# A change to a kernel

A Trainium2 kernel in Tile. Each change is traced through the code before it is run; then its result is given, and at the end why.

## The inputs

From the reference program:

~~~python
D_MODEL = 1024
BATCH = 1
SEQ = 128
DEPTH = 2
DEC_BATCH = 1
DEC_SEQ = 256
PAST_LEN = 128
GRID_W = 64
HEAD_DIM = 64
SCALE = HEAD_DIM ** -0.5
Q_BLOCK = 128
A_HEADS = 8
A_KV_HEADS = 2
A_WINDOW = 128
A_BLOCK = 128
A_Q = A_HEADS * HEAD_DIM
A_KV = A_KV_HEADS * HEAD_DIM
A_COLS = A_Q + 2 * A_KV
B_HEADS = 8
B_W = B_HEADS * HEAD_DIM
B_COLS = 3 * B_W
NA_ROWS = 8
NA_COLS = 16
NA_COL_BLOCK = 16
NA_COL_SPAN = NA_COL_BLOCK + NA_COLS
C_HEADS = 8
C_WIDTH = C_HEADS * HEAD_DIM
DECAY_RANK = 64
ICLR_RANK = 64
GATE_RANK = 128
C_COLS = 3 * C_WIDTH + 2 * DECAY_RANK + 2 * ICLR_RANK + GATE_RANK
SHIFT_WIDTH = 3
GN_EPS = 64e-5
GATE_COLS = 3 * D_MODEL
IN_COLS = A_COLS + B_COLS + C_COLS + GATE_COLS
D_FF = 2816
N_MOD = 9
ROPE_BASE = 10000.0
LN_EPS = 1e-5
NEG_INF = -1e30
ALPHA = (2 * DEPTH) ** 0.25
BETA = (8 * DEPTH) ** -0.25
kernel_name = 'hybrid_dit_window_natten_rwkv7_step'
~~~

The reference program's inputs, by name, type and shape:

~~~text
x_prompt: float32 [1, 128, 1024]
x_sample: float32 [1, 256, 1024]
cache_attn_k: float32 [1, 2, 128, 2, 64]
cache_attn_v: float32 [1, 2, 128, 2, 64]
cache_na_k: float32 [1, 2, 128, 8, 64]
cache_na_v: float32 [1, 2, 128, 8, 64]
state_rwkv: float32 [1, 2, 2, 8, 64, 64]
c: float32 [1, 1024]
c_ctx: float32 [1024]
w_ada: float32 [2, 1024, 9216]
b_ada: float32 [2, 9216]
ffn1_w_in: float32 [2, 1024, 5632]
ffn1_w_out: float32 [2, 2816, 1024]
ffn2_w_in: float32 [2, 1024, 5632]
ffn2_w_out: float32 [2, 2816, 1024]
w_in: float32 [2, 1024, 7296]
w_shift: float32 [2, 3, 1920]
attn_sink: float32 [2, 8]
na_rpb: float32 [2, 8, 15, 31]
decay_w0: float32 [2, 2, 512]
decay_up: float32 [2, 2, 64, 512]
iclr_a0: float32 [2, 2, 512]
iclr_up: float32 [2, 2, 64, 512]
gate_up: float32 [2, 128, 512]
k_k: float32 [2, 512]
k_a: float32 [2, 512]
r_k: float32 [2, 8, 64]
gn_g: float32 [2, 512]
gn_b: float32 [2, 512]
proj_a: float32 [2, 512, 1024]
proj_b: float32 [2, 512, 1024]
proj_c: float32 [2, 512, 1024]
w_out: float32 [2, 1024, 1024]
ln_g: float32 [2, 3, 1024]
ln_b: float32 [2, 3, 1024]
~~~

## The kernel

This version passes the check below. Parts that the changes do not touch are left out, as marked.

~~~python
from contextlib import ExitStack
from itertools import chain
import numpy as np
import concourse.bass as bass
import concourse.tile as tile
from concourse import mybir
F32 = mybir.dt.float32
F32R = mybir.dt.float32r
AF = mybir.ActivationFunctionType
ALU = mybir.AluOpType
AX = mybir.AxisListType
P = 128
D = 1024
NTOK = 384
NCTX = 128
NLAT = 256
KD = D // P
FF = 2816
NF = FF // P
DEPTH = 2
HD = 64
ALPHA = float((2 * DEPTH) ** 0.25)
LN_EPS = 1e-5
GN_EPS = 64e-5
DECAY = float(np.exp(-0.5))
UNIT = 8
RA = 0.3
OB = 200
OA = 50
SB = range(0,20)
SF = range(0,8,2)
FR = 0.3
PHASE = [0] * 4 + [1] * 3 + [2] * 4 + [3] * 10
RATES = (0.4, 0.2, 0.8, 0.3)
LAT = (0.2, 0.2, 0.0, 0.4)
RS = 2
RP = 7
OC = 100
PIL = 3
GAPS = (2, 1, 2, 0)
NF1 = ((32, 16), (32, 0))
NF2 = ((24, 16), (8, 0))
JF = (4, 7, 7)
JX = (7, 7, 7)
HB = 5
LEAD = 3
ZL = ((), (0, 1), (2, 3), (4, 5, 6, 7))
SIB = 4
ZT = 1
YG = (6, 7)
XG = range(8)
YA = 4
SOON = (4, 6, 8)
AHD = (4,)
HV = (3,)
AB = 6
XP = ('gggggg','nc','nggc','nc','nnnc','nnnpppppppp','nnn','nnnc','cc','c')
WY = (0.5, 0.5, 0.5, 1.5, 1, 1.5, 1, 1)
SCB = 2
LATE = 1
XS = 4
P3V = 0
PNV = 0
A0 = 4
A1 = 16
C_FIRST = ["tw", "al", "k0", "r0", "v0", "k1", "r1", "v1"]
CH = 64
NCH = NTOK // CH
NCC, NCL = NCTX // CH, NLAT // CH
NU = 2 * NCH
STREAMS = ((0, NCTX), (NCTX, NTOK))
GRID_W = 64
A_Q0, A_K0, A_V0 = 0, 512, 640
B_Q0, B_K0, B_V0 = 768, 1280, 1792
C_0 = 2304
C_R, C_K, C_V = C_0, C_0 + 512, C_0 + 1024
C_W, C_A, C_G = C_0 + 1536, C_0 + 1664, C_0 + 1792
G_0 = 4224
def _cols(start):
    return np.arange(start, start + P)
def _a_q_cols(m):
    return np.concatenate([np.arange(HD) + A_Q0 + HD * m, np.arange(HD) + A_Q0 + HD * (m + 4)])
C_ORDER = [C_W, C_A, C_G] + [C_K + P * i for i in range(4)] + [C_R + P * i for i in range(4)] + [C_V + P * i for i in range(4)]
CONST_COLS = {}
def _consts():
    groups = ([], [], [])
    def add(name, a, g=0):
        parts = groups[g]
        a = np.asarray(a, np.float32)
        full = np.zeros((P, a.shape[1]), np.float32)
        full[: a.shape[0]] = a
        CONST_COLS[name] = (sum(p.shape[1] for p in parts), a.shape[1])
        parts.append(full)
# ... lines 94 to 119 left out
    add("cos", np.tile(np.cos(ang), (4, 1)), 1)
    add("sin", np.tile(np.sin(ang), (4, 1)), 1)
# ... lines 122 to 124 left out
    add("gmask", np.tile(np.concatenate([incl, strict], 1), (2, 1)))
# ... lines 126 to 144 left out
    add("one65", np.tile(np.arange(NCH * (CH + 1)) % (CH + 1) == CH, (P, 1)))
# ... lines 146 to 148 left out
CONSTS, CONSTS_A, CONSTS_M = _consts()
VEC = {}
def _vec_layout():
    off = 0
    for name, n in (
        ("b_ada", 72), ("ln_g", 24), ("ln_b", 24), ("w_shift", 45), ("decay_w0", 8), ("iclr_a0", 8),
        ("k_k", 4), ("k_a", 4), ("r_k", 4), ("gn_g", 4), ("gn_b", 4),
    ):
        VEC[name] = (off, n)
        off += n
    return off
NVEC = _vec_layout()
WS_UNITS = DEPTH * (2 * NF * 16 + 2 * NF * 8 + 57 * 8 + 96 + 64) // UNIT
WS_SHAPE = (WS_UNITS, P, UNIT * P)
ADA = [(0, [0, 4, 1, 5]), (0, [2, 6, 3, 7])] + [(l, list(range(g, g + 4))) for l in range(DEPTH) for g in range(0 if l else 8, 36, 4)]
def _layout(inp):
# ... lines 165 to 167 left out
    out["xt"] = np.ascontiguousarray(x.T.reshape(KD, P, NTOK).transpose(1, 0, 2))
    cc = np.stack([f["c_ctx"], f["c"][0]], 1)
    out["cc"] = np.ascontiguousarray(cc.reshape(KD, P, 2).transpose(1, 0, 2))
    wa = f["w_ada"].reshape(DEPTH, KD, P, 36, 256)
    out["wada"] = np.stack([wa[l][:, :, gs].reshape(KD, P, 1024) for l, gs in ADA])
    def col(v):
        return v.reshape(-1, P).T
# ... lines 175 to 203 left out
def _weights(inp, order):
    f = {k: np.asarray(inp[k]) for k in {o[0] for o in order}}
    arows = np.concatenate([_a_q_cols(m) for m in range(4)])
    n = len(order)
    assert n == WS_UNITS * UNIT
    ws = np.empty((WS_UNITS, P, UNIT, P), next(iter(f.values())).dtype)
    for i, (name, l, k, c) in enumerate(order):
        rows = arows[P * k : P * k + P] if name == "proj_a" else np.arange(P * k, P * k + P)
        cols = _a_q_cols(c[1]) if isinstance(c, tuple) else slice(c, c + P)
        ws[i // UNIT, :, i % UNIT] = f[name][l, rows][:, cols]
    return ws.reshape(WS_SHAPE)
OUT_SHAPES = {
# ... lines 216 to 222 left out
def _unlayout(r):
    y = r["yt"].transpose(1, 0, 2).reshape(D, NTOK).T
    yp = np.ascontiguousarray(y[:NCTX])[None]
    ys = np.ascontiguousarray(y[NCTX:])[None]
    def heads(a, n):
        return np.ascontiguousarray(a.reshape(DEPTH, n, HD, P).transpose(0, 3, 1, 2))[None]
    st = r["o_st"].reshape(DEPTH, 2, HD, 4, 2, HD)
    st = np.ascontiguousarray(st.transpose(0, 4, 3, 1, 5, 2).reshape(DEPTH, 2, 8, HD, HD))[None]
    return (yp, ys, heads(r["o_ka"], 2), heads(r["o_va"], 2), heads(r["o_kb"], 8), heads(r["o_vb"], 8), st)
class Engine:
    def __init__(self, engine):
        self.engine, self.last = engine, None
    def __getattr__(self, name):
        f = getattr(self.engine, name)
        def issue(*a, **k):
            self.last = f(*a, **k)
            return self.last
        return issue
def trunk(tc, I, O, order, taps=None, stop=None):
    nc = tc.nc
    PS = bass.MemoryType.PSUM
    es = ExitStack()
    V, S, G, T = Engine(nc.vector), Engine(nc.scalar), Engine(nc.gpsimd), nc.tensor
    def then(*engines):
        st = ExitStack()
        for e in engines or (V, S, G):
            if e.last is not None:
                st.enter_context(tc.issue_after(e.last.ins))
        return st
    taps = taps or {}
    cpool = es.enter_context(tc.tile_pool(name="consts", bufs=1))
    lpool = es.enter_context(tc.tile_pool(name="layer", bufs=1))
    ring = es.enter_context(tc.tile_pool(name="ring", bufs=2))
    act = es.enter_context(tc.tile_pool(name="acts", bufs=1))
    psum = es.enter_context(tc.tile_pool(name="psum", bufs=1, space=PS))
    con = cpool.tile([P, CONSTS.shape[1]], F32, name="con")
    conM = cpool.tile([P, CONSTS_M.shape[1]], F32, name="conM")
    conA = [None]
    def C(name, rows=P):
        o, n = CONST_COLS[name]
        src = conM if name in ("asel", "asel2", "osel") else conA[0] if name in ("rot", "cos", "sin", "maska", "maskb") else con
        return src[:rows, o : o + n]
    def ps(tag, bufs, name="ps"):
        return psum.tile([P, 512], F32, tag=tag, bufs=bufs, name=name)
    def mmp(name="mm"):
        return ps("mm", 3, name)
    def atp(name="at"):
        return ps("at", 3, name)
    def rwp(name="rw"):
        return ps("rw", 2, name)
    class Stream:
        def __init__(self):
            self.unit = 0
            self.left = []
            self.offset, self.parts, self.steady = 1500, 1, True
        def take(self, name, l, col, n, k0=0):
            order.extend((name, l, k, col) for k in range(k0, k0 + n))
            while len(self.left) < n:
                if self.steady:
                    with tc.high_priority(offset=self.offset):
                        self.fetch()
                else:
                    self.fetch(self.offset)
            got, self.left = self.left[:n], self.left[n:]
            return got
        def ahead(self):
            if len(self.left) <= UNIT and self.unit < WS_UNITS:
                self.fetch(self.offset)
        def take_block(self, name, l, k, col):
            return self.take(name, l, col, 1, k)[0]
        def fetch(self, offset=0):
            with tc.high_priority(offset=offset) if offset else ExitStack():
                raw = ring.tile([P, UNIT * P], F32, tag="raw", bufs=3, name="raw")
                nc.sync.dma_start(out=raw, in_=I["ws"][self.unit])
            self.unit += 1
            hi = ring.tile([P, UNIT * P], F32R, tag="hi", bufs=2, name="hi")
            lo = ring.tile([P, UNIT * P], F32R, tag="lo", bufs=2, name="lo")
# ... lines 300 to 306 left out
    def block3(out, w, x, first, last):
        (wh, wl), (xh, xl) = w, x
        T.matmul(out, wh, xh, start=first, stop=False)
        T.matmul(out, wh, xl, start=False, stop=False)
        return T.matmul(out, wl, xh, start=False, stop=last)
    def mm3(out, chunks, xs):
        n = len(chunks)
        for k, (w, x) in enumerate(zip(chunks, xs)):
            block3(out, w, x, k == 0, k == n - 1)
    def mm3_steps(out, chunks, xs, step=2):
        n = len(chunks)
        for k0 in range(0, n, step):
            for k in range(k0, min(n, k0 + step)):
                (wh, wl), (xh, xl) = chunks[k], xs[k]
                T.matmul(out, wh, xh, start=(k == 0), stop=False)
                T.matmul(out, wh, xl, start=False, stop=False)
                T.matmul(out, wl, xh, start=False, stop=(k == n - 1))
            if k < n - 1:
                yield 0.48 * step
    def split(dst_h, dst_l, src, lo_eng):
        S.activation(out=dst_h, in_=src, func=AF.Copy)
        lo_eng.tensor_tensor(out=dst_l, in0=src, in1=dst_h.bitcast(F32), op=ALU.subtract)
    cc = cpool.tile([P, KD, 2], F32, name="cc")
    with tc.high_priority(offset=10000):
        nc.sync.dma_start(out=cc, in_=I["cc"])
    with tc.high_priority(offset=8800):
        nc.sync.dma_start(out=conM, in_=I["constm"])
    with tc.high_priority(offset=100):
        nc.sync.dma_start(out=con, in_=I["consts"])
    cs = cpool.tile([P, KD, 32], F32, name="cs")
    V.memset(cs, 0.0)
    S.activation(out=cs[:, :, 0:2], in_=cc, func=AF.Silu)
    mods, vecs = {}, {}
    def load_vec(l):
        v = lpool.tile([P, NVEC], F32, tag="vec", bufs=2, name=f"vec{l}")
        nc.sync.dma_start(out=v, in_=I["vec"][l])
        vecs[l] = v
        mods[l] = lpool.tile([P, 72, 2], F32, tag="mods", bufs=2, name=f"mods{l}")
    def vcol(l, name):
        o, n = VEC[name]
        return vecs[l][:, o : o + n]
    steps = [(i, k) for i in range(2, len(ADA)) for k in range(KD)]
    ada_acc, due, late = [None], [], []
    def ada_beside(pool, n):
        if n:
            ada_sum(1)
        for _ in range(min(n, len(steps))):
            i, k = steps.pop(0)
            l = ADA[i][0]
            with tc.high_priority(offset=100):
                if l not in mods:
                    load_vec(l)
                w = pool.tile([P, 4 * 256], F32, tag="adaw", bufs=AB, name="adaw")
                nc.sync.dma_start(out=w, in_=I["wada"][i, k])
            if k == 0:
                ada_acc[0] = [pool.tile([P, 4 * 256], F32, tag=f"acc{s}", bufs=2, name="acc") for s in range(2)]
# ... lines 363 to 372 left out
    def ada_sum(age=0):
        for d in due[:]:
            if d[0] and age:
                d[0] -= age
                continue
            due.remove(d)
            _, (l, gs), accs = d
            pa = rwp("ada")
            for s, acc in enumerate(accs):
                for g in range(4):
                    T.matmul(pa[32 * g : 32 * g + 32, :256], C("osel")[:, 32 * s : 32 * s + 32], acc[:, 256 * g : 256 * g + 256], start=(s == 0), stop=(s == 1))
            ada_out(l, gs, pa)
    def ada_out(l, gs, pa):
        ev = lpool.tile([P, 256], F32, tag="adae", bufs=1, name="adae")
        S.activation(out=ev, in_=pa[:, :256], func=AF.Copy)
        late.append((l, gs, ev))
# ... lines 389 to 406 left out
    def mod(l, i, c, s):
        return mods[l][:, i * KD + c, s : s + 1]
    ax = [act.tile([P, NTOK], F32, name=f"ax{c}") for c in range(KD)]
    zs = [tuple(act.tile([P, NTOK + 4], F32R, name=f"{n}{c}") for n in ("zh", "zl")) for c in range(KD)]
    hs = [(zh[:, :NTOK], zl[:, :NTOK]) for zh, zl in zs]
    hh, hl = zip(*hs)
    def tap(name, c, src):
        if name in taps:
            nc.sync.dma_start(out=taps[name][:, c], in_=src)
    class Norm:
        def __init__(self, pool, l, j, gate_i, half, nxt):
            self.pool, self.l, self.j, self.half, self.nxt, self.ht = pool, l, j, half, nxt, {}
            if half:
                g = pool.tile([P, KD, 2], F32, name="gate")
# ... lines 421 to 429 left out
            self.gb = gb = lpool.tile([P, KD, 2, 2], F32, tag="gb", name="gb")
# ... lines 431 to 437 left out
            self.ag = ag = lpool.tile([P, 2, KD], F32, tag="ag", name="ag")
            V.tensor_scalar(out=ag[:, 0, :], in0=lg, scalar1=ALPHA, scalar2=None, op0=ALU.mult)
            V.tensor_scalar(out=ag[:, 1, :], in0=lb, scalar1=ALPHA, scalar2=None, op0=ALU.mult)
        def z(self, c):
            if self.nxt is None:
                return
            zh, zl = zs[c]
            for s, (a, b) in enumerate(STREAMS):
                S.activation(out=zh[:, a:b], in_=ax[c][:, a:b], func=AF.Copy, scale=self.gb[:, c, 0, s : s + 1])
                V.scalar_tensor_tensor(out=zl[:, a:b], in0=ax[c][:, a:b], scalar=self.gb[:, c, 0, s : s + 1], in1=zh[:, a:b].bitcast(F32), op0=ALU.mult, op1=ALU.subtract)
        def add(self, c, po):
            pool = self.pool
            y = ax[c]
            for s, (a, b) in enumerate(STREAMS):
                V.scalar_tensor_tensor(out=y[:, a:b], in0=po[:, a:b], scalar=self.gate[:, c, s : s + 1], in1=y[:, a:b], op0=ALU.mult, op1=ALU.add)
            if c == 0:
                S.activation(out=pool.tile([P, 1], F32, name="warm"), in_=y[:, 0:1], func=AF.Sqrt, scale=0.0, bias=C("leps"))
            if c == 1:
                self.sa = pool.tile([P, NTOK], F32, name="sa")
                G.tensor_tensor(out=self.sa, in0=ax[0], in1=y, op=ALU.add)
            elif c in (2, 3):
                G.tensor_tensor(out=self.sa, in0=self.sa, in1=y, op=ALU.add)
            if c < 4:
                return
            if c == 4:
                V.tensor_tensor(out=y, in0=y, in1=self.mu, op=ALU.subtract)
                self.square(c)
                self.ss = self.sq
                return
            self.square(c)
            for i in ZL[c - 4]:
                with then(*((S, V) if ZT and i < 5 else (S,))):
                    self.z(i)
            if c == 7:
                return
            if c == 5:
                G.tensor_tensor(out=self.sa, in0=ax[4], in1=y, op=ALU.add)
            else:
                G.tensor_tensor(out=self.sa, in0=self.sa, in1=y, op=ALU.add)
            V.tensor_tensor(out=self.ss, in0=self.ss, in1=self.sq, op=ALU.add)
            if c == 6:
                G.tensor_tensor(out=self.ss, in0=self.ss, in1=self.s0, op=ALU.add)
        def pilot(self):
            pm = atp("pilot")
            T.matmul(pm[:, :NTOK], C("invd").to_broadcast([P, P]), self.sa, start=True, stop=True)
            self.mu = self.pool.tile([P, NTOK], F32, name="mu")
# ... lines 484 to 493 left out
        def products(self, chunks, xs, c):
            po = mmp("po")
            for n, _ in enumerate(mm3_steps(po[:, :NTOK], chunks, xs)):
                if n == 1 and c == PIL + 1:
                    self.pilot()
            self.add(c, po)
        def square(self, c, on_pool=False):
            keep = {0: "s0", 4: "ss"}.get(c)
            self.sq = self.pool.tile([P, NTOK], F32, tag=keep or "sq", bufs=1 if keep else 2, name="sq")
            if on_pool:
                G.tensor_tensor(out=self.sq, in0=ax[c], in1=ax[c], op=ALU.mult)
            else:
                S.activation(out=self.sq, in_=ax[c], func=AF.Square)
        def finish(self, head=iter(())):
            pool, l, j = self.pool, self.l, self.j
            def gap(n, after=None):
                with tc.issue_after(after.ins) if after is not None else ExitStack():
                    for _ in range(n):
                        next(head, None)
            gap(GAPS[0])
            st, self.mean = atp("stat"), atp("mean")
            for i, t in enumerate((self.sa, self.ss, ax[7], self.sq)):
                if i == 2:
                    sv = pool.tile([P, 6], F32, name="sv")
# ... lines 518 to 525 left out
            dd = pool.tile([P, 3], F32, name="dd")
# ... lines 527 to 530 left out
            rs = pool.tile([P, 3], F32, name="rs")
# ... lines 532 to 538 left out
            if self.nxt is None:
                cp = pool.tile([P, NTOK], F32, name="rss")
# ... lines 541 to 546 left out
        def centre(self, c0, c1):
            for c in range(c0, c1):
                with then(V):
                    V.tensor_tensor(out=ax[c], in0=ax[c], in1=self.mean[:, :NTOK], op=ALU.subtract)
        def h(self, pool, c):
            self.ht[c] = h = pool.tile([P, NTOK], F32, tag="h", bufs=HB, name="h")
            g1, b1 = self.gb[:, c, 0], self.gb[:, c, 1]
            V.tensor_scalar(out=h[:, :NCTX], in0=ax[c][:, :NCTX], scalar1=g1[:, 0:1], scalar2=b1[:, 0:1], op0=ALU.mult, op1=ALU.add)
            if c in HV:
                V.tensor_scalar(out=h[:, NCTX:], in0=ax[c][:, NCTX:], scalar1=g1[:, 1:2], scalar2=b1[:, 1:2], op0=ALU.mult, op1=ALU.add)
            else:
                S.activation(out=h[:, NCTX:], in_=ax[c][:, NCTX:], func=AF.Identity, scale=g1[:, 1:2], bias=b1[:, 1:2])
        def split(self, c):
            split(hh[c], hl[c], self.ht.pop(c), G)
        def x(self):
            for c in range(KD):
                with then(G):
                    (G if c in XG else V).tensor_scalar(out=ax[c], in0=ax[c], scalar1=self.ag[:, 0, c : c + 1], scalar2=self.ag[:, 1, c : c + 1], op0=ALU.mult, op1=ALU.add)
                tap(f"x{self.l}_{self.j}", c, ax[c])
    class Head:
        def __init__(self, l, tiles, blocks):
            self.l = l
            self.tiles, self.done = {}, 0
            self.steps = self.run((tiles, (mmp, rwp)), iter(blocks))
# ... lines 571 to 588 left out
        def begin(self, pool, norm, job, at, lead=None):
            self.pool = pool
            self.mean, self.rs = (pool.tile([P, NTOK], F32, name=n) for n in ("hmean", "hrs"))
            S.activation(out=self.rs, in_=norm.rs[:, :NTOK], func=AF.Copy)
            S.activation(out=self.mean, in_=norm.mean[:, :NTOK], func=AF.Copy)
            def y(c):
                e, r = (G, self.rs) if c in YG else (V, norm.rs)
                with then(e):
                    e.tensor_tensor(out=ax[c], in0=ax[c], in1=r[:, :NTOK], op=ALU.mult)
            for c in YG:
                y(c)
            def prepare(c):
                if c not in YG:
                    y(c)
                with then(S, V):
                    norm.h(pool, c)
# ... lines 605 to 608 left out
            for c in range(KD):
# ... lines 610 to 615 left out
                if c + YA < KD:
                    prepare(c + YA)
                if c == KD - 1 and lead:
                    lead()
                for n in range(at.count(c)):
                    with then():
                        job()
                    if n == 0 and c == KD - 1:
                        with then(S, V):
                            stream.ahead()
            next(self.steps, None)
        def scaled(self, key, out, scale=1.0):
            pz = self.tiles.pop(key)
            wb = self.pool.tile([P, 4], F32, tag="wb", bufs=2, name="wb")
            V.tensor_scalar(out=wb[:, 0:2], in0=pz[:, NTOK : NTOK + 2], scalar1=-1.0, scalar2=None, op0=ALU.mult)
            V.tensor_scalar(out=wb[:, 2:4], in0=pz[:, NTOK + 2 : NTOK + 4], scalar1=scale, scalar2=None, op0=ALU.mult)
            for s, (a, b) in enumerate(STREAMS):
                V.scalar_tensor_tensor(out=out[:, a:b], in0=self.mean[:, a:b], scalar=wb[:, s : s + 1], in1=pz[:, a:b], op0=ALU.mult, op1=ALU.add)
            V.tensor_tensor(out=out, in0=out, in1=self.rs, op=ALU.mult)
            return [wb[:, 2 + s : 3 + s] for s in range(2)]
        def activation(self, key, out, func=AF.Identity, scale=1.0):
            bias = self.scaled(key, out, scale)
            for (a, b), col in zip(STREAMS, bias):
                S.activation(out=out[:, a:b], in_=out[:, a:b], func=func, scale=scale, bias=col)
    def ffn_head(l, name):
        return Head(l, (mmp, mmp, rwp), [(name + "_w_in", o + P * i) for i in range(3) for o in (0, FF)][:5])
    def mixer_head(l):
        return Head(l, (mmp, mmp, rwp), [("w_in", A_K0), ("w_in", A_V0), ("w_in", ("aq", 0)), ("w_in", G_0), ("w_in", G_0 + P)])
    def gated(i, l, name, pool, xs, head, first):
        tiles = tuple(head[0].tiles) if head else ()
        ka, kg = ((name + "_w_in", o + P * i) for o in (0, FF))
        si = pool.tile([P, NTOK], F32, tag="si", bufs=SIB, name="si")
# ... lines 648 to 661 left out
        if kg in tiles:
            sg = pool.tile([P, NTOK], F32, tag="si", bufs=SIB, name="sg")
# ... lines 664 to 672 left out
        uh = pool.tile([P, NTOK], F32R, name=f"uh{i}")
        ul = pool.tile([P, NTOK], F32R, name=f"ul{i}")
# ... lines 675 to 679 left out
    def ffn(l, name, j, gate_i, nxt, next_head, n, n_out, head=None, first=None):
        first = first or {}
        with ExitStack() as st:
            pool = st.enter_context(tc.tile_pool(name=f"ffn{l}{j}", bufs=1))
            adap = st.enter_context(tc.tile_pool(name=f"ada{l}{j}", bufs=1))
# ... lines 685 to 687 left out
            def lead():
                stream.steady = True
                for i in range(LEAD):
                    key = (name + "_w_in", (FF, 0)[i % 2] + P * (2 + (i + 1) // 2))
                    first[key] = pa = atp("first")
                    mm3(pa[:, :NTOK], stream.take(key[0], l, key[1], KD), hs)
            for i in range(2 * NF):
                if i % 2 == 0 and i // 2 >= A0:
                    upto = min(n, n * (i // 2 - A0 + 1) // A1)
                    ada_beside(adap, upto - done)
                    done = upto
                if i in (2 * A0 - 2, 2 * (A0 + A1)):
                    ada_flush()
                if head and i < 3:
                    if i == 0:
                        head[0].begin(pool, head[1], lambda: next(parts), JF, lead)
                    continue
                next(parts)
                if head and i == 5:
                    head[1].x()
            next(parts, None)
# ... lines 709 to 721 left out
    axd = es.enter_context(tc.tile_pool(name="axd", bufs=1, space=bass.MemoryType.DRAM))
    def mixer(l, nxt, next_head, head):
        spill = axd.tile([P, KD, NTOK], F32, name=f"axd{l}")
        gcd = axd.tile([P, KD, NTOK], F32, name=f"gcd{l}")
        with ExitStack() as st:
            keep = st.enter_context(tc.tile_pool(name=f"keep{l}", bufs=1))
            w = {}
            oa, ob = [], []
            with tc.tile_pool(name=f"att{l}", bufs=1) as pool:
                ca = pool.tile([P, CONSTS_A.shape[1]], F32, name="ca")
# ... lines 732 to 735 left out
            with tc.tile_pool(name=f"rw{l}", bufs=1) as pool:
                stream.offset, stream.parts = 100, 2
                dense[:] = [mixer_fill(l, keep, pool, w, ob, gcd), 0.0]
                def add(cost, until=None):
                    dense[1] += cost
                    while dense[1] > 0 or until is not None and until not in w:
                        with tc.issue_after(rw_last[0].ins):
                            b = next(dense[0], None)
                        if b is None:
                            break
                        dense[1] -= b
                for cost in rwkv_gen(l, pool, keep, w, oc, add):
                    add(cost)
                add(1e9)
                stream.offset, stream.parts = 1500, 1
            with tc.tile_pool(name=f"mo{l}", bufs=1) as pool:
                ms = []
                for m in range(KD):
                    gc = pool.tile([P, NTOK], F32, tag="gc", bufs=4, name="gc")
                    nc.sync.dma_start(out=gc, in_=gcd[:, m])
                    run(project(l, "proj_c", m, gc, oc))
                    mh, ml = (pool.tile([P, NTOK], F32R, name=f"{n}{m}") for n in ("mh", "ml"))
# ... lines 758 to 769 left out
    def gate(l, i, m, th, head=None):
        key = ("w_in", G_0 + D * i + P * m)
        if head is not None and key in head.tiles:
            head.activation(key, th, AF.Tanh, 0.5)
            return
        pz = mmp("pz")
        yield from mm3_steps(pz[:, :NTOK], stream.take(key[0], l, key[1], KD), hs)
        S.activation(out=th, in_=pz[:, :NTOK], func=AF.Tanh, scale=0.5)
        yield 0.96
    def gate_tile(keep):
        return keep.tile([P, NTOK], F32, tag="gate", bufs=2, name="gt")
    def project(l, name, m, th, os):
        pp = mmp("pp")
        yield from mm3_steps(pp[:, :NTOK], stream.take(name, l, P * m, 4), os)
        V.scalar_tensor_tensor(out=th, in0=th, scalar=1.0, in1=pp[:, :NTOK], op0=ALU.add, op1=ALU.mult)
        if th is not ax[m]:
            G.tensor_tensor(out=ax[m], in0=ax[m], in1=th, op=ALU.add)
        yield 0.96
    def run(steps):
        for _ in steps:
            pass
    def front_fill(l, keep, pool, w, oa, need, head):
        conv = conv_gen(l, keep, pool, w, C_FIRST)
        todo = {"g": (1, (gate(l, 0, i, ax[i], head) for i in range(KD))), "p": (0.5, (project(l, "proj_a", i, ax[i], oa) for i in range(KD)))}
        def some(plan):
            for x in plan:
                if x in todo:
                    yield from next(todo[x][1])
                else:
                    for cost in need if x == "n" else conv:
                        if cost == 0:
                            break
                        yield cost
        for plan in XP:
            yield sum(todo[x][0] if x in todo else 1 for x in plan), some(plan)
    def gate_c(l, keep, m, gcd):
        th = gate_tile(keep)
        yield from gate(l, 2, m, th)
        nc.sync.dma_start(out=gcd[:, m], in_=th)
    def mixer_fill(l, keep, pool, w, ob, gcd):
        for m in range(KD):
            if m == 0:
                yield from conv_gen(l, keep, pool, w, ["gl"])
            elif m in (2, 4):
                yield from conv_gen(l, keep, pool, w, [f"{n}{m // 2 + 1}" for n in "krv"])
            th = gate_tile(keep)
            yield from gate(l, 1, m, th)
            yield from project(l, "proj_b", m, th, ob)
        for m in range(KD):
            yield from gate_c(l, keep, m, gcd)
    def softmax(pool, views, nk, sinks):
        n = len(views)
        nm = pool.tile([P, n], F32, tag="nm", bufs=3, name="nm")
        for i, v in enumerate(views):
            V.tensor_reduce(out=nm[:, i : i + 1], in_=v, axis=AX.X, op=ALU.max)
        if sinks is not None:
            if sinks.shape[1] != n:
                sinks = sinks.to_broadcast([P, n])
            V.tensor_tensor(out=nm, in0=nm, in1=sinks, op=ALU.max)
        V.tensor_scalar(out=nm, in0=nm, scalar1=-1.0, scalar2=None, op0=ALU.mult)
        sm = pool.tile([P, n], F32, tag="sm", bufs=3, name="sm")
        pe = pool.tile([P, n, nk], F32, tag=f"pe{nk}", bufs=2, name="pe")
        for i, v in enumerate(views):
            S.activation(out=pe[:, i, :], in_=v, func=AF.Exp, bias=nm[:, i : i + 1], accum_out=sm[:, i : i + 1])
        if sinks is not None:
            V.tensor_tensor(out=nm, in0=nm, in1=sinks, op=ALU.add)
            S.activation(out=nm, in_=nm, func=AF.Exp)
            V.tensor_tensor(out=sm, in0=sm, in1=nm, op=ALU.add)
        V.reciprocal(sm, sm)
# ... lines 839 to 841 left out
    def transposed(pe, nk, pts):
        for i in range(pe.shape[1]):
            pt = rwp("pt")
            for b in range(nk // P):
                att_last[0] = T.transpose(pt[:, b * P : (b + 1) * P], pe[:, i, b * P : (b + 1) * P], C("ident"))
            S.activation(out=pts[i], in_=pt[:, :nk].rearrange("p (b q) -> p b q", q=P), func=AF.Copy)
    def token_major(pool, src, tag):
        pt = rwp("vt")
        for b in range(3):
            T.transpose(pt[:, b * P : (b + 1) * P], src[:, b * P : (b + 1) * P], C("ident"))
        vt = pool.tile([P, 3, P], F32, tag=tag, bufs=2, name=tag)
        S.activation(out=vt, in_=pt[:, :NTOK].rearrange("p (b q) -> p b q", q=P), func=AF.Copy)
        return vt
    def half(e):
        return slice(HD * e, HD * e + HD)
    def key_stack(pool, src, e, bufs):
        kh = pool.tile([P, NTOK], F32R, tag=f"kh{e}", bufs=bufs, name="kh")
        kl = pool.tile([P, NTOK], F32R, tag=f"kl{e}", bufs=bufs, name="kl")
        a, b = half(e), half(1 - e)
        S.activation(out=kh[a], in_=src[a], func=AF.Copy)
        V.tensor_tensor(out=kl[a], in0=src[a], in1=kh[a].bitcast(F32), op=ALU.subtract)
        S.activation(out=kh[b], in_=src[a], func=AF.Copy)
        V.tensor_copy(kl[b], kl[a].bitcast(F32))
        return kh, kl
    def query_stack(pool, src, e):
        q = pool.tile([P, NLAT], F32R, tag=f"qs{e}", bufs=2, name="qs")
        a, b = half(e), half(1 - e)
        S.activation(out=q[a], in_=src[a], func=AF.Copy)
        V.tensor_tensor(out=q[b], in0=src[a], in1=q[a].bitcast(F32), op=ALU.subtract)
        return q
    def heads_pair(pool, q_ctx, q_lat, k_ctx, kst, vt, v_cache, bias, sinks, keep, name, done, backward=False):
# ... lines 873 to 880 left out
        def latent(e):
            views = []
            for t in range(2):
                sl = atp("sl")
                for i in range(2):
                    att_last[0] = T.matmul(sl[:, :NTOK], qs[e][:, t * P : (t + 1) * P], kst[e][i], start=(i == 0), stop=(i == 1))
                bias(sl, e, t)
                views.append(sl[:, :NTOK])
            return softmax(pool, views, NTOK, None if sinks is None else sinks[:, e : e + 1])
        def latent_t(e, pe):
            pt = pool.tile([P, 2, 3, P], F32, tag="ptl", bufs=2, name="ptl")
            transposed(pe, NTOK, [pt[:, 0], pt[:, 1]])
            return pt
        pe0 = latent(0)
        yield
        ptc = pool.tile([P, 2, 1, P], F32, tag="ptc", bufs=2, name="ptc")
# ... lines 897 to 912 left out
        oh = keep.tile([P, NTOK], F32R, tag=f"{name}h", name=f"{name}h")
        ol = keep.tile([P, NTOK], F32R, tag=f"{name}l", name=f"{name}l")
        for a, b in STREAMS:
            src = po[:, a:b]
            if backward and a:
                src = src[:, ::-1]
            split(oh[:, a:b], ol[:, a:b], src, V)
        done.append((oh, ol))
        yield
    def rope(pool, src, dst):
        pr = rwp("rope")
        T.matmul(pr[:, :NLAT], C("rot"), src[:, NCTX:], start=True, stop=True)
        t = pool.tile([P, NLAT], F32, tag="ropet", bufs=2, name="ropet")
        V.tensor_tensor(out=t, in0=pr[:, :NLAT], in1=C("sin"), op=ALU.mult)
        G.tensor_tensor(out=dst, in0=src[:, NCTX:], in1=C("cos"), op=ALU.mult)
        V.tensor_tensor(out=dst, in0=dst, in1=t, op=ALU.add)
    att_last = [None]
    def attention(l, pool, keep, w, oa, ob, head, spill):
# ... lines 931 to 933 left out
        def step(fill):
            now = [f for f in soon if f[0] <= 0]
            for f in soon:
                f[0] -= 1
            with tc.issue_after(att_last[0].ins) if att_last[0] is not None else ExitStack():
                cost = next(fill, None)
                for f in now:
                    soon.remove(f)
                    f[1]()
            return cost
        att_last[0] = None
        head[0].begin(pool, head[1], lambda: next(need), JX)
# ... lines 946 to 954 left out
        def start(m):
            while m not in ready:
                step(fill)
            pairs.append(heads_pair(pool, *ready[m], keep, f"o{m % 4}", oa if m < 4 else ob, m >= 4))
            next(pairs[m])
# ... lines 960 to 963 left out
        for m in range(9):
# ... lines 965 to 967 left out
            for o, part in zip((0, 1, 1, 0, 0, 0, 0, None), WY):
# ... lines 969 to 974 left out
                while debt > 0:
                    cost = step(fill)
                    if cost is None:
                        break
                    debt -= cost
            while step(fill) is not None:
                pass
        while soon:
            step(iter(()))
    def proj(l, col, name):
        pz = mmp(name)
        yield from mm3_steps(pz[:, :NTOK], stream.take("w_in", l, col, KD), hs)
        return pz
    def to_sbuf(l, col, name, out, head, scale=1.0):
        key = ("w_in", col)
        if key in head.tiles:
            head.activation(key, out, scale=scale)
            return
        pz = yield from proj(l, col, name)
        S.activation(out=out, in_=pz[:, :NTOK], func=AF.Copy, scale=scale)
        yield 0.96
    def branch_a(l, pool, ready, soon, head):
        sink = pool.tile([P, 8], F32, name="sink")
        nc.sync.dma_start(out=sink, in_=I["sink"][l].unsqueeze(0).to_broadcast([P, 8]))
        cv = pool.tile([P, P], F32, name="cva")
        nc.sync.dma_start(out=cv, in_=I["cva"][l])
        kr = pool.tile([P, NTOK], F32, tag="kr", bufs=1, name="kr")
        nc.sync.dma_start(out=kr[:, NLAT:], in_=I["cka"][l])
        kx = pool.tile([P, NTOK], F32, name="kx")
        vx = pool.tile([P, NTOK], F32, tag="vx", bufs=1, name="vx")
        kst, vt = [], []
        def keys():
            rope(pool, kx, kr[:, :NLAT])
            kst.extend(key_stack(pool, kr, e, 2) for e in range(2))
        yield from to_sbuf(l, A_K0, "pk", kx, head)
        nc.sync.dma_start(out=O["o_ka"][l], in_=kx[:, :NCTX])
        soon.append([LATE, keys])
        yield 0.0
        yield from to_sbuf(l, A_V0, "pv", vx, head)
        nc.sync.dma_start(out=O["o_va"][l], in_=vx[:, :NCTX])
        soon.append([LATE, lambda: vt.append(token_major(pool, vx, "vt"))])
        yield 0.0
        def bias(sl, e, t):
            a = P if t == 0 else 0
            V.tensor_tensor(out=sl[:, a : a + P], in0=sl[:, a : a + P], in1=C("maska")[:, t * P : (t + 1) * P], op=ALU.add)
        for m in range(4):
            qx = pool.tile([P, NTOK], F32, tag="qx", bufs=2, name="qx")
            yield from to_sbuf(l, ("aq", m), "pq", qx, head, 0.125)
            def queries(m=m, qx=qx):
                qr = pool.tile([P, NLAT], F32, tag="qr", bufs=2, name="qr")
                rope(pool, qx, qr)
                ready[m] = (qx[:, :NCTX], qr, kx[:, :NCTX], kst, vt[0], cv, bias, sink[:, m : m + 5 : 4])
            soon.append([LATE, queries])
            yield 0.0
    def branch_b(l, pool, ready, soon):
        cvb = pool.tile([P, 4, P], F32, name="cvb")
        nc.sync.dma_start(out=cvb, in_=I["cvb"][l].rearrange("p (a b) -> p a b", b=P))
        for m in range(4):
            bm = pool.tile([P, 2, 2, 4, GRID_W], F32, tag="bm", bufs=2, name="bm")
# ... lines 1034 to 1044 left out
            kr = pool.tile([P, NTOK], F32, tag="kr", bufs=1, name="krb")
            nc.sync.dma_start(out=kr[:, NLAT:], in_=I["ckb"][l][:, m])
            pz = yield from proj(l, B_K0 + P * m, "pkb")
            kc = pool.tile([P, NCTX], F32, tag="kc", bufs=2, name="kc")
            S.activation(out=kc, in_=pz[:, :NCTX], func=AF.Copy)
# ... lines 1050 to 1053 left out
            yield 0.0
            pz = yield from proj(l, B_V0 + P * m, "pvb")
            vx = pool.tile([P, NTOK], F32, tag="vx", bufs=1, name="vxb")
            S.activation(out=vx, in_=pz[:, :NTOK], func=AF.Copy)
# ... lines 1058 to 1061 left out
            yield 0.0
            pz = yield from proj(l, B_Q0 + P * m, "pqb")
            qx = pool.tile([P, NTOK], F32, tag="qx", bufs=2, name="qxb")
            S.activation(out=qx[:, :NCTX], in_=pz[:, :NCTX], func=AF.Copy, scale=0.125)
            S.activation(out=qx[:, NCTX:], in_=pz[:, NCTX:NTOK][:, ::-1], func=AF.Copy, scale=0.125)
            def bias(sl, e, t, bv=bv):
                V.tensor_tensor(out=sl[:, :NLAT], in0=sl[:, :NLAT], in1=bv[:, 2 * t + e, :], op=ALU.add)
# ... lines 1069 to 1071 left out
    C_INDEX = {n: i for i, n in enumerate(["tw", "al", "gl"] + [f"{x}{i}" for x in "krv" for i in range(4)])}
    def conv_gen(l, keep, pool, w, names):
        wsh = vcol(l, "w_shift")
        late = []
        for nm in names:
            i = C_INDEX[nm]
            pz = mmp("pc")
            for n, cost in enumerate(mm3_steps(pz[:, :NTOK], stream.take("w_in", l, C_ORDER[i], KD), hs)):
                if n == 1 and late:
                    late.pop()()
                yield cost
            o = keep.tile([P, NTOK], F32, tag=("r" if nm[0] == "r" else nm), bufs=(2 if nm[0] == "r" else 1), name=nm)
            S.activation(out=o, in_=pz[:, :NTOK], func=AF.Copy, scale=wsh[:, 3 * i + 1 : 3 * i + 2])
            for a, b in STREAMS:
                V.scalar_tensor_tensor(out=o[:, a + 1 : b], in0=pz[:, a : b - 1], scalar=wsh[:, 3 * i : 3 * i + 1], in1=o[:, a + 1 : b], op0=ALU.mult, op1=ALU.add)
                V.scalar_tensor_tensor(out=o[:, a : b - 1], in0=pz[:, a + 1 : b], scalar=wsh[:, 3 * i + 2 : 3 * i + 3], in1=o[:, a : b - 1], op0=ALU.mult, op1=ALU.add)
            w[nm] = o
            if nm == "tw":
                S.activation(out=o, in_=o, func=AF.Tanh)
            elif nm == "gl":
                S.activation(out=o, in_=o, func=AF.Tanh, scale=0.5)
                V.tensor_scalar(out=o, in0=o, scalar1=0.5, scalar2=0.5, op0=ALU.mult, op1=ALU.add)
            elif nm[0] == "k":
                p = int(nm[1])
                sq = gate_tile(keep)
                S.activation(out=sq, in_=o, func=AF.Square, scale=vcol(l, "k_k")[:, p : p + 1])
                def norms(p=p, sq=sq):
                    pss = mmp("kss")
                    head_sums(pss, sq)
                    w[f"rn{p}"] = rn = keep.tile([P, 6], F32, name=f"rn{p}")
                    S.activation(out=rn, in_=pss[:, 0:6], func=AF.Sqrt)
                    V.tensor_scalar(out=rn, in0=rn, scalar1=1e-12, scalar2=None, op0=ALU.max)
                    V.reciprocal(rn, rn)
                late.append(norms)
            elif nm == "al":
                ka = keep.tile([P, 2, 4], F32, name="ka2")
                V.tensor_scalar(out=ka[:, 0], in0=vcol(l, "k_a"), scalar1=0.5, scalar2=None, op0=ALU.mult)
                V.tensor_scalar(out=ka[:, 1], in0=vcol(l, "k_a"), scalar1=-0.5, scalar2=1.0, op0=ALU.mult, op1=ALU.add)
                w["ka"] = ka
                hb = keep.tile([P, 2, 8], F32, name="hb")
                V.tensor_scalar(out=hb[:, 0], in0=vcol(l, "decay_w0"), scalar1=0.5, scalar2=None, op0=ALU.mult)
                V.tensor_scalar(out=hb[:, 1], in0=vcol(l, "iclr_a0"), scalar1=0.5, scalar2=None, op0=ALU.mult)
                w["hb"] = hb
            yield 0.96
            yield 0.0
    def head_sums(out, sq):
        for b in range(3):
            T.matmul(out[:, 2 * b : 2 * b + 2], sq[:, b * P : (b + 1) * P], C("sel"), start=True, stop=True)
    def head_spread(pool, rn):
        rb = pool.tile([P, 3, 2, HD], F32, tag="rb", bufs=1, name="rb")
        V.tensor_copy(rb, rn.rearrange("p (b e) -> p b e", e=2).unsqueeze(3).to_broadcast([P, 3, 2, HD]))
        pe = rwp("spread")
        for b in range(3):
            rtr(pe[:, b * P : (b + 1) * P], rb[:, b].rearrange("p e f -> p (e f)"))
        return pe[:, :NTOK]
    def rev(ap, d):
        return ap[:, ::-1] if d else ap
    rw_last = [None]
    dense = [None, 0.0]
    rate = [FR]
    def beside(k, m, n):
        dense[1] += rate[0] * max(n / 600 / (4 if m <= 32 else 2 if m + k <= P else 1), 0.055)
        while dense[1] > 0 and dense[0] is not None:
            with tc.issue_after(rw_last[0].ins):
                b = next(dense[0], None)
            if b is None:
                return
            dense[1] -= b
    def rmm(out, lhs, rhs, **k):
        rw_last[0] = T.matmul(out, lhs, rhs, **k)
        beside(lhs.shape[0], int(np.prod(lhs.shape[1:])), int(np.prod(rhs.shape[1:])))
    def rtr(out, src):
        rw_last[0] = T.transpose(out, src, C("ident"))
        beside(P, P, P)
    def chunk_ids(d, j):
        return (j, NCC + j) if d == 0 else (NCL + j, j)
    def idx_slice(t, d, j, both):
        a, b = chunk_ids(d, j)
        if not both:
            return t[:, b : b + 1]
        if a < b:
            return t[:, a : b + 1 : b - a]
        return t[:, a : (b - 1 if b else None) : b - a]
    def quad(d, h):
        return slice(HD * d + 32 * h, HD * d + 32 * h + 32)
    def ahead(steps, offset):
        while True:
            with tc.high_priority(offset=offset):
                cost = next(steps, None)
            if cost is None:
                return
            yield cost
    def rwkv_gen(l, pool, keep, w, oc, add):
        gt = pool.tile([P, 2 * NU + 4, 3 * CH], F32, name="gt")
        end = gt[:, 2 * NU :].rearrange("p u x -> p (u x)")
        V.memset(end, 0.0)
        V.memset(end[:, 0:256:17], 1.0)
        t16 = end[:, 0:256].rearrange("p (a b) -> p a b", b=16)
        z1 = end[:, 256 : 256 + 32 * NU].rearrange("p (u t) -> p u t", t=32)
        fix = (gt, end, t16, z1)
        xs = [{} for _ in range(4)]
        for cost in rwkv_prepare(l, 0, w, pool, xs[0]):
            yield RP * cost
        for p in range(4):
            back = ahead(rwkv_scan(l, p - 1, w, pool, keep, oc, xs[p - 1]), OC) if p else iter(())
            front = ahead(rwkv_prepare(l, p + 1, w, pool, xs[p + 1]), OA) if p < 3 else iter(())
            rate[0] = RATES[0]
            for i, cost in enumerate(ahead(rwkv_chunks(l, p, w, pool, fix, xs[p]), OB)):
                rate[0] = RATES[PHASE[i + 1]]
                yield LAT[PHASE[i]] * cost
                if i == 0:
                    add(0, f"v{min(p + 1, 3)}")
                if i in SB:
                    yield RA * next(back, 0)
                if i in SF:
                    yield RA * next(front, 0)
            rate[0] = FR
            for b in chain(back, front):
                yield RA * b
        dense[1] = 0.0
        for cost in ahead(rwkv_scan(l, 3, w, pool, keep, oc, xs[3]), 500):
            yield RS * cost
    def gd(gt, d):
        return gt[:, NU * d : NU * d + NU]
    def ec(t):
        return t.rearrange("p (e c) n -> p c e n", e=2)
    def ch(t):
        return t.rearrange("p (c t) -> p c t", t=CH)
    def rwkv_prepare(l, p, w, pool, x):
        k, r, v = (w[f"{n}{p}"] for n in ("k", "r", "v"))
        cols = slice(p * P, (p + 1) * P)
        wl = pool.tile([P, 2, P], F32, tag="wl", bufs=1, name="wl")
        nc.sync.dma_start(out=wl[:, 0], in_=I["dup_w"][l][:, cols])
        nc.sync.dma_start(out=wl[:, 1], in_=I["dup_a"][l][:, cols])
        x["st0"] = st0 = pool.tile([P, 2, HD], F32, tag="st0", bufs=2, name="st0")
        nc.sync.dma_start(out=st0, in_=I["st0"][l][:, p])
        nkk = pool.tile([P, NTOK], F32, tag="nkk", bufs=1, name="nkk")
# ... lines 1209 to 1211 left out
        for d in range(2):
            rmm(pws[d][:, :NTOK], wl[half(d), 0, :], w["tw"][half(d), :], start=True, stop=True)
        ths = []
        for d in range(2):
            th = pool.tile([P, NTOK], F32, tag="th", bufs=2, name="th")
# ... lines 1217 to 1220 left out
        for d in range(2):
            rmm(pas[d][:, :NTOK], wl[half(d), 1, :], w["al"][half(d), :], start=True, stop=True)
        x["vv"] = vv = pool.tile([P, NCH, 2, CH], F32, tag="vv", bufs=1, name="vv")
        G.tensor_copy(vv[:, :, 0, :], ch(v)[:, ::-1, ::-1])
        S.activation(out=vv[:, :, 1, :], in_=ch(v), func=AF.Copy)
        x["pcs"] = pcs = pool.tile([P, 2, 2, NCL], F32, tag="pcs", bufs=2, name="pcs")
        x["arc"] = arc = pool.tile([P, 2, NCH, 2, CH], F32, tag="arc", bufs=2, name="arc")
        x["bk"] = []
        kds = []
        for d in range(2):
            ta = pool.tile([P, NTOK], F32, tag="ta", bufs=1, name="ta")
            S.activation(out=ta, in_=rev(pas[d][:, :NTOK], d), func=AF.Tanh, scale=0.5, bias=w["hb"][:, 1, 4 * d + p : 4 * d + p + 1])
            prods = []
            for nm, sc, bc in (("wq", -0.5 * DECAY, "dneg"), ("wi", 0.5 * DECAY, "dpos")):
                t = pool.tile([P, NCH, CH + 1], F32, tag=nm, bufs=1, name=nm)
# ... lines 1236 to 1244 left out
            kd = pool.tile([P, NTOK], F32, tag="kd", bufs=2, name="kd")
# ... lines 1246 to 1249 left out
            bk = pool.tile([P, NCH, 2, CH], F32, tag="bk", bufs=2, name="bk")
# ... lines 1251 to 1259 left out
        bo = pool.tile([P, NTOK], F32, tag="ta", bufs=1, name="bo")
# ... lines 1261 to 1267 left out
    def rwkv_chunks(l, p, w, pool, fix, x):
# ... lines 1269 to 1287 left out
        lu = pool.tile([P, 16, 32], F32, tag="tx", bufs=2, name="lu")
# ... lines 1289 to 1292 left out
        lf = pool.tile([P, 32 * NU], F32, tag="z2", bufs=1, name="l16")
# ... lines 1294 to 1297 left out
        pr = pool.tile([P, 512], F32, tag="tx", bufs=2, name="pr")
# ... lines 1299 to 1307 left out
        uvs = [pool.tile([P, NU, HD], F32, tag=f"uv{d}", bufs=1, name=f"uv{d}") for d in range(2)]
# ... lines 1309 to 1316 left out
        atq = pool.tile([P, NU, P], F32, tag="atq", bufs=1, name="atq")
# ... lines 1318 to 1330 left out
        xt = pool.tile([P, 16, CH], F32, tag="xt", bufs=1, name="xt")
        yr = pool.tile([P, 16, 32], F32, tag="yr", bufs=1, name="yr")
        for h in range(2):
            if h == 0:
                ty = pool.tile([P, 16, 32], F32, tag="tx", bufs=2, name="ty")
# ... lines 1336 to 1338 left out
            tx = pool.tile([P, 16, 32], F32, tag="tx", bufs=2, name="tx")
# ... lines 1340 to 1365 left out
        z2 = pool.tile([P, 32 * NU], F32, tag="z2", bufs=1, name="z2").rearrange("p (u t) -> p u t", t=32)
# ... lines 1367 to 1394 left out
        x["mt"] = mt = pool.tile([P, 2, NCH, HD], F32, tag="mt", bufs=1, name="mt")
        x["nt"] = nt = pool.tile([P, 2, NCH, HD], F32, tag="nt", bufs=1, name="nt")
        x["yt"] = yt = pool.tile([P, 2, NCH, CH], F32, tag="yt", bufs=1, name="yt")
        x["rp"] = rp = pool.tile([P, 2, NCH, CH], F32, tag="rp", bufs=1, name="rp")
# ... lines 1399 to 1410 left out
        for nm, dst in (("pn", nt), ("py", yt)):
            for d in range(2):
                pn = atp(nm)
                for c in range(NCH):
                    for e in range(2):
# ... lines 1416 to 1418 left out
                        rmm(pn[half(e), c * HD : (c + 1) * HD], lhs, rhs, start=True, stop=True)
                if d and PNV:
                    V.tensor_copy(dst[:, d], pn[:, : NCH * HD].rearrange("p (c t) -> p c t", t=HD))
                else:
                    S.activation(out=dst[:, d], in_=pn[:, : NCH * HD].rearrange("p (c t) -> p c t", t=HD), func=AF.Copy)
            yield 0.5
    def rwkv_scan(l, p, w, pool, keep, oc, x):
# ... lines 1426 to 1428 left out
        gu = pool.tile([P, P], F32, tag="gu", bufs=1, name="gu")
        nc.sync.dma_start(out=gu, in_=I["gup"][l][:, cols])
        pg = rwp("gg")
        rmm(pg[:, :NTOK], gu, w["gl"], start=True, stop=True)
        V.scalar_tensor_tensor(out=v, in0=v, scalar=vcol(l, "gn_b")[:, p : p + 1], in1=pg[:, :NTOK], op0=ALU.add, op1=ALU.mult)
        gp = pool.tile([P, NTOK], F32, tag="gp", bufs=1, name="gp")
        S.activation(out=gp, in_=pg[:, :NTOK], func=AF.Copy, scale=vcol(l, "gn_g")[:, p : p + 1])
        state = None
        for j in range(NCL):
            both = j < NCC
            lo = 0 if both and j else 1
            sp = pool.tile([P, 2, 2, HD], F32, tag="sp", bufs=2, name="sp")
            pc = pcs[:, :, lo:2, j].unsqueeze(3).to_broadcast([P, 2, 2 - lo, HD])
# ... lines 1442 to 1455 left out
            if j < NCL - 1:
                nst = pool.tile([P, 2, 2, HD], F32, tag="state", bufs=2, name="state")
# ... lines 1458 to 1472 left out
        sq = pool.tile([P, NTOK], F32, tag="th", bufs=2, name="gsq")
# ... lines 1474 to 1478 left out
        rn = pool.tile([P, 6], F32, tag="grn", bufs=1, name="grn")
# ... lines 1480 to 1483 left out
        oh = keep.tile([P, NTOK], F32R, tag=f"o{p}h", name=f"och{p}")
        ol = keep.tile([P, NTOK], F32R, tag=f"o{p}l", name=f"ocl{p}")
# ... lines 1486 to 1488 left out
    with es:
        with tc.tile_pool(name="init", bufs=1) as pool:
# ... lines 1491 to 1495 left out
            def products(n, last):
                for c, key, w in waiting[:n]:
                    with tc.issue_after(last.ins):
                        last = block3(first[key][:, :NTOK], w, hs[c], c == 0, c == KD - 1)
                del waiting[:n]
                return last
            for c0 in range(0, KD, 2):
# ... lines 1503 to 1505 left out
                for k in range(0, KD, 2):
                    w = pool.tile([P, 2, 512], F32, tag="adaw", bufs=KD, name="adaw")
# ... lines 1508 to 1513 left out
                for c in range(c0, c0 + 2):
                    t = pool.tile([P, NTOK], F32, name=f"xt{c}")
# ... lines 1516 to 1526 left out
                for c, x in enumerate(xt, c0):
                    h = pool.tile([P, NTOK], F32, tag="h0", bufs=4, name="h0")
                    g1 = pool.tile([P, 2], F32, tag="g10", bufs=4, name="g10")
# ... lines 1530 to 1545 left out
def kernel(**inputs):
    import concourse.bacc as _bacc
    from concourse.bass_utils import run_bass_kernel_spmd as _run
    arrays = _layout(inputs)
    nc = _bacc.Bacc("TRN2", target_bir_lowering=False, num_devices=1)
    I = {n: nc.dram_tensor(n, a.shape, mybir.dt.from_np(a.dtype), kind="ExternalInput").ap() for n, a in arrays.items()}
    I["ws"] = nc.dram_tensor("ws", WS_SHAPE, F32, kind="ExternalInput").ap()
    O = {n: nc.dram_tensor(n, s, F32, kind="ExternalOutput").ap() for n, s in OUT_SHAPES.items()}
# ... lines 1554 to 1560 left out
~~~

## The check

Each version is built for the chip and then run in the instruction-level simulator with its race detector on. The run must end, and the outputs must be finite and agree with the reference within bounds. A version can fail by a data race, a semaphore race, a deadlock, NaN or inf, wrong values, a read of memory that it has not written, or a refusal by the build. The simulator fills memory that was never written with NaN and refuses most reads of bytes that still belong to an earlier tile. Tile gives a tile its slot at its first write; tiles of one tag take their slots in the order in which the code first writes them, while other ready work may be reordered; a deadlock over slots is found when the kernel is built.

## Change 1, to the kernel above

~~~diff
--- before.py
+++ after.py
@@ -29,9 +29,9 @@
 OA = 50
 SB = range(0,20)
 SF = range(0,8,2)
-FR = 0.3
+FR = 0.35
 PHASE = [0] * 4 + [1] * 3 + [2] * 4 + [3] * 10
-RATES = (0.4, 0.2, 0.8, 0.3)
+RATES = (0.45, 0.25, 0.9, 0.35)
 LAT = (0.2, 0.2, 0.0, 0.4)
 RS = 2
 RP = 7
@@ -54,16 +54,17 @@
 AHD = (4,)
 HV = (3,)
 AB = 6
-XP = ('gggggg','nc','nggc','nc','nnnc','nnnpppppppp','nnn','nnnc','cc','c')
+XP = ('gggggg','nc','nggc','nc','nnnc','nnnpp','nnnpp','nnnpp','pp','c')
 WY = (0.5, 0.5, 0.5, 1.5, 1, 1.5, 1, 1)
 SCB = 2
 LATE = 1
+FIRST = 3
 XS = 4
 P3V = 0
 PNV = 0
 A0 = 4
 A1 = 16
-C_FIRST = ["tw", "al", "k0", "r0", "v0", "k1", "r1", "v1"]
+C_FIRST = ["tw", "al", "k0", "r0", "v0"]
 CH = 64
 NCH = NTOK // CH
 NCC, NCL = NCTX // CH, NLAT // CH
@@ -809,7 +810,7 @@
     def mixer_fill(l, keep, pool, w, ob, gcd):
         for m in range(KD):
             if m == 0:
-                yield from conv_gen(l, keep, pool, w, ["gl"])
+                yield from conv_gen(l, keep, pool, w, ["k1", "r1", "v1", "gl"])
             elif m in (2, 4):
                 yield from conv_gen(l, keep, pool, w, [f"{n}{m // 2 + 1}" for n in "krv"])
             th = gate_tile(keep)
@@ -1178,7 +1179,7 @@
             rate[0] = RATES[0]
             for i, cost in enumerate(ahead(rwkv_chunks(l, p, w, pool, fix, xs[p]), OB)):
                 rate[0] = RATES[PHASE[i + 1]]
-                yield LAT[PHASE[i]] * cost
+                yield LAT[PHASE[i]] * cost + (FIRST if p == 0 and i == 6 else 0)
                 if i == 0:
                     add(0, f"v{min(p + 1, 3)}")
                 if i in SB:
~~~

### Trace

1. The diff, hunk by hunk.
- Hunk 1: `FR` 0.3 to 0.35, and `RATES` raised. These feed `rate[0]` in `beside`, which sets how fast `dense[0]` (`mixer_fill`) is advanced between RWKV matmuls.
- Hunk 2: `XP` plans 5 to 8 rewritten. `FIRST = 3` added. `C_FIRST` loses "k1", "r1", "v1". This touches `front_fill`, `conv_gen`, the `keep` tags k1, r, v1, gate, `rn{p}`, PSUM tag mm, `ax[m]`, and `oa`.
- Hunk 3: `mixer_fill` at m == 0 runs `conv_gen` on ["k1", "r1", "v1", "gl"] instead of ["gl"]. This touches `w[...]`, tags r (bufs=2) and gate (bufs=2), and the stream order.
- Hunk 4: an extra cost of 3 is yielded at p == 0, i == 6. It touches `dense[1]` only.

2. Letter counts in `XP`.
- Old 'c': plans 1, 2, 3, 4 give 4; plan 7 gives 1; 'cc' gives 2; 'c' gives 1. The total is 8, equal to the old `C_FIRST`.
- New 'c': plans 1 to 4 give 4, and plan 9 gives 1. The total is 5, equal to the new length, and each 'c' ends at one name's `yield 0.0`.
- 'p': 2+2+2+2 = 8 = KD. 'g' stays 8.
- 'n': 1+1+1+1+3+3+3+3 = 16 in both versions, at the same plans.
- No generator runs dry and no projection is dropped.

3. Is `oa` complete when `project` reads it? The first 'p' still stands in plan 5 after 'nnn', the same position as before, and the others come later. `mm3_steps` takes `n = len(chunks)` = 4 and indexes `xs[k]`, so `oa[0..3]` must exist by then. The gates into `ax[i]` (plans 0 and 2) precede all projections.

4. Are the `oa` slots reused? `start` names outputs `f"o{m % 4}"`, so pair 4 allocates tags `o0h` and `o0l` in `keep` (bufs=1), which `oa[0]` also uses. Every `project` of "proj_a" reads all four `oa` entries. Before the change all eight projections were traced in plan 5. Now they are traced in plans 5, 6, 7 and 8, and pairs 4 to 7 likely write `ob` in those same rounds. The `oh` tile of pair 4 is a new tile object, so it gets its slot only when `oa[0]` is released, after the reads of plan 8. No bytes are clobbered and the values stay right. The open question is a cycle.

5. What waits on pair 4's output?
- The write is `split(oh[:, a:b], ol[:, a:b], src, V)` from `po`, a PSUM tile. Its allocation is in left-out lines 897 to 912.
- While `oh` has no slot, `po` stays held.
- The attention PSUM tags are at (3 slots) and rw (2 slots).
- Pairs 5, 6 and 7 each take two `atp("sl")` tiles per head and `rwp("pt")` tiles, and each leaves its own `po`, blocked until `oa[1..3]` are released.

6. What do the late projections wait on?
- `step` wraps each fill step in `tc.issue_after(att_last[0].ins)`, where `att_last` is the latest matmul or transpose traced by an attention pair. The projections of plans 6, 7 and 8 therefore have edges to attention matmuls of the pairs running at that time.
- The stream tags raw (3), hi (2) and lo (2) are first written in code order. Plan 7's proj_a chunks come after plan 7's 'nnn' chunks, so those projections must be consumed first.
- The 'n' results in turn use `kr` (bufs=1), `vx` (bufs=1), `qx` (bufs=2) and `kc` (bufs=2); `qx` and `kc` are freed only as earlier pairs proceed.

7. Aligning plans with pairs.
- `branch_a` has 6 'n' steps (k, v, q0..q3) and `branch_b` has 3 per pair.
- 6 + 12 = 18, against 16 in `XP`. `begin` runs `next(need)` three times (`JX = (7, 7, 7)`), and the generators' final returns account for the rest, so some steps precede the plans.
- With 3 steps taken before the plans, plans 1 to 3 finish branch A (steps 4 to 6), plan 4 prepares pair 4, plan 5 pair 5, plan 6 pair 6, and plan 7 pair 7. That uses 3 + 15 = 18 steps, and one 'n' is spare or covers a left-out step.
- Each pair is prepared about one round ahead of most of its steps. So pair 4 runs near plan 5, pair 5 near plan 6, and pair 6 near plan 7.
- The old placement, all 'p' in plan 5, fits this: plan 5 is the one window where `oa` is complete and `ob[0]` is not yet needed.

8. Following the PSUM hold.
- Pair 4's `po` is held until plan 8's projections finish, and pair 5's and pair 6's likewise.
- Plan 8's projections are queued behind `att_last` of a late pair (6 or 7).
- If `po` is an `atp` tile: pairs 4 and 5 hold 2 of 3 slots. Pair 6's `latent` needs two `sl` tiles live together, since `softmax` makes one `nm` from both views before the exps. Only one slot is left, so the second `sl` never gets one.
- If `po` is an `rwp` tile: pairs 4 and 5 hold both slots, and the `pt` transposes of pair 6 starve.
- If `po` is an `mmp` tile: three held tiles leave the projections' own `pp` without a slot.
- In each case the late matmuls stall, the projections ordered behind them stall, `oa` is never released, and `po` never drains. This is a cycle over slots.
- The exact mapping of rounds sits in left-out lines 960 to 974, so the round in which the cycle closes is not shown. The printed edges give the cycle whenever plan 8 is traced during pair 6 or later.

9. Deferred norms in `conv_gen`.
- Front list: k0's `norms` is popped at n == 1 of r0, which is now plan 9. `sq` holds one gate slot until then. No other `gate_tile` is taken in attention, because the gates write `ax[i]`.
- Plan 9 is a single 'c' and there are only four earlier ones: tw, al, k0 and r0 run in plans 1 to 4, and v0 in plan 9. This corrects the line above: r0 is plan 4, so `rn0` is made early.
- In the new list, k1's norms pop during r1, before the list ends.

10. Is pair 1's data ready? `add(0, f"v{min(p + 1, 3)}")` at p = 0, i = 0 drives the fill until "v1" is in `w`. The first `next(front)` comes after it, so k1, r1, v1 and `rn1` exist when `rwkv_prepare(l, 1)` starts.

11. Is `w["gl"]` ready? It now comes fourth. It is first read in `rwkv_scan(0)`, at p = 1, i = 0, after `add(0, "v2")`. The fill produces gl before k2, so the key exists.

12. Tag r (bufs=2) holds r0 and r1 as before. r2 comes at m == 2, whose timing moves with the faster rates and `FIRST`. The added k1, r1 and v1 ahead of it in the fill offset this, and it lies after the attention section. The stream totals are unchanged, so the `WS_UNITS` assertion holds.

13. Weighing. Data readiness, the counts and space all close. The one serious finding is steps 4 to 8: readers of `oa` were moved past the point where `ob` needs the same bufs=1 tags, with PSUM tiles held meanwhile and `issue_after` tying the projections to later attention matmuls. A slot cycle is found at build time, before any run-time fault. The residual chance of a pass rests on the unseen round mapping. The forecast is a deadlock.

Verdict before the run: it deadlocks (chance of passing: 17 in 100).

### Result

The version deadlocked.

~~~text
DeadlockException: Deadlock detected!
Tile bm_4904 (needed by I-4905, InstDMACopy from kernel.py::1041) is waiting for a slot of tag 'bm' (without tag= or offset=, a tile's tag is its name) of pool 'att0' (bufs=2); all of that tag's slots are held by bm_4362, bm_4633.
Tile o0h_4688 (needed by I-4690, InstActivation from kernel.py::239) is waiting for a slot of tag 'o0h' (without tag= or offset=, a tile's tag is its name) of pool 'keep0' (bufs=1); all of that tag's slots are held by o0h_3661.
Tile hi_4920 (needed by I-4922, InstActivation from kernel.py::239) is waiting for a slot of tag 'hi' (without tag= or offset=, a tile's tag is its name) of pool 'ring' (bufs=2); all of that tag's slots are held by hi_4763, hi_4833.
Tile sl_4777 (needed by I-4778, InstMatmult from kernel.py::887) is waiting for a slot of tag 'at' of pool 'psum' (bufs=3); all of that tag's slots are held by po_4477, po_4748, sl_4773.
Tile raw_5102 (needed by I-5103, InstDMACopy from kernel.py::297) is waiting for a slot of tag 'raw' (without tag= or offset=, a tile's tag is its name) of pool 'ring' (bufs=3); all of that tag's slots are held by raw_4918, raw_4995, raw_5032.
If the tiles on a line above must be live at the same time, raise bufs= for their tag or give some of them another tag.
  line 1556, in kernel: with tile.TileContext(nc) as tc:
~~~

## Trying a fix

Steps 4 to 8 found this fault. `o0h_4688` waits for `o0h_3661`, which `proj_a` still has to read; `po_4477` and `po_4748` with `sl_4773` hold the three `at` slots, so `sl_4777` starves, the `atp` case of step 8. `hi_4920` and `raw_5102` queue behind that. All eight `p` must stay in plan 5.

~~~diff
--- before.py
+++ after.py
@@ -55,5 +55,5 @@
 HV = (3,)
 AB = 6
-XP = ('gggggg','nc','nggc','nc','nnnc','nnnpp','nnnpp','nnnpp','pp','c')
+XP = ('gggggg','nc','nggc','nc','nnn','nnnpppppppp','nnn','nnn','c','c')
 WY = (0.5, 0.5, 0.5, 1.5, 1, 1.5, 1, 1)
 SCB = 2
~~~

All readers of `oa` are traced in plan 5 again, as in the passing kernel, so the `o0h` slot no longer waits for readers traced in plans 6 to 8. Counts are `g` 8, `n` 16, `p` 8 and `c` 5; r0 moves to plan 8, so no plan is empty. No tile is added. New risks are the fewer fill steps in plans 4, 7 and 8 than in the passing kernel, k0's gate slot held longer, and a hidden RWKV fault from k1, r1, v1 entering `mixer_fill`. A pass is more likely. Chance of passing: 76 in 100.

The patched version passed the check.

The run confirms that with all eight 'p' back in plan 5 the build orders every tile and the simulator passes; the patched version was not run on a chip. The patch cures the fault. It gives up the spread of the projections over plans 5 to 8, and moves r0 from plan 4 to plan 8, a move that no run tested alone. "All eight `p` must stay in plan 5" is too strong: separate tags for `ob` would cut the wait too, if they fit, which was not tried. "`n` 16" is false: 1+1+1+3+3+3+3 = 15.

## Why change 1 failed

The deciding rule is that a slot is released only after its tile's last access, here a proj_a read; the code and the message show it. Every proj_a `project` reads all four `oa` entries, so the eighth 'p' releases the slot that the later pair's output needs. Before the change, `'nnnpppppppp'` protected these lines: it traced all those readers in plan 5. The tag reuse remains after the patch, but no reader of `oa` is traced in plans 6 to 8 any more. The message lists the held slots but not the `issue_after` edges; that link of the cycle is read from `step`, and the rounds in which the plans are traced are in left-out lines.

On a chip. The build stops while the instructions are being ordered, so no program exists and nothing reaches a chip.

The trace in hindsight. Step 4 found the shared `o0h` tag and step 8 closed the cycle; the message confirms its `atp` case.

Step 2: "1+1+1+1+3+3+3+3 = 16" is false; plan 4 has three, so the sum is 1+1+1+3+3+3+3 = 15.
Step 7: "against 16 in `XP`" and "one 'n' is spare" are false; 3 + 15 = 18 exactly. For the same reason "the generators' final returns account for the rest" is false: no rest remains. "The one window" for plan 5 is unsupported: the lines that map the rounds are left out, and no run placed all eight 'p' in another plan.
Step 9: "r0, which is now plan 9" is false; r0 is plan 4 in change 1, as the step itself corrected.

Steps 5, 7 and 8 rested on left-out lines for `po`'s tag and the round mapping. The result settles the tag: at. It does not name the pair whose `sl` stalls, but `heads_pair` takes `po` before its second `latent`: with the `po` of pairs 4 and 5 held, it is pair 5's own second `latent` that lacks a slot, so step 8's "Pair 6" is wrong. The patched version keeps the changed `C_FIRST`, `mixer_fill`, rates and `FIRST`, and its pass shows no fault in what steps 10 to 12 cover.

To carry over. When a schedule change moves readers of a tile later, list who next allocates its tag (bufs=1 here) and which other slots (PSUM here) that writer's inputs hold while it waits. Then check whether any ordering, such as an `issue_after` edge or the first-write order of a shared tag, places the moved readers behind work that needs those slots.
